# A change to a kernel

A Trainium2 kernel in Tile for eight cores. Each change is traced through the code before it is run; then its result is given, and at the end why.

## The inputs

From the reference program:

~~~python
D_MODEL = 1024
BATCH = 1
SEQ = 1024
DEPTH = 2
GRID_W = 64
ATTN_Q_HEADS = 8
ATTN_KV_HEADS = 2
ATTN_HEAD_DIM = 64
ATTN_WIDTH = ATTN_Q_HEADS * ATTN_HEAD_DIM
ATTN_KV_WIDTH = ATTN_KV_HEADS * ATTN_HEAD_DIM
Q_BLOCK = 128
RET_HEADS = 4
RET_HEAD_DIM = 128
RET_WIDTH = RET_HEADS * RET_HEAD_DIM
RET_CHUNK = 128
N_BRANCHES = 2
ROPE_THETA = 10000.0
EPS = 1e-6
IN_SPLITS = (ATTN_WIDTH, ATTN_KV_WIDTH, ATTN_KV_WIDTH, ATTN_WIDTH,
             RET_WIDTH, RET_WIDTH, RET_WIDTH, RET_WIDTH, N_BRANCHES * D_MODEL)
D_IN = sum(IN_SPLITS)
kernel_name = "hybrid_gqa_retention_gated_encoder"
_drawn_inputs = setup_float32
def setup_float32(seed: int = 0) -> dict:
    key = jax.random.key(0)
    ks = jax.random.split(key, 14)
    f32 = jnp.float32
    x = jax.random.normal(ks[0], (BATCH, SEQ, D_MODEL), f32)
    norm_g = 1.0 + 0.02 * jax.random.normal(ks[1], (DEPTH, D_MODEL), f32)
    w_in = jax.random.normal(ks[2], (DEPTH, D_MODEL, D_IN), f32) * D_MODEL ** -0.5
    attn_q_norm = 1.0 + 0.02 * jax.random.normal(ks[3], (DEPTH, ATTN_HEAD_DIM), f32)
    attn_k_norm = 1.0 + 0.02 * jax.random.normal(ks[4], (DEPTH, ATTN_HEAD_DIM), f32)
    base_logit = jnp.log(2.0 ** (5.0 + jnp.arange(RET_HEADS, dtype=f32)) - 1.0)
    ret_decay_fwd = base_logit[None] + 0.1 * jax.random.normal(ks[5], (DEPTH, RET_HEADS), f32)
    ret_decay_bwd = base_logit[None] + 0.1 * jax.random.normal(ks[6], (DEPTH, RET_HEADS), f32)
    ret_gn_w = 1.0 + 0.02 * jax.random.normal(ks[7], (DEPTH, RET_WIDTH), f32)
    w_branch_attn = jax.random.normal(ks[8], (DEPTH, ATTN_WIDTH, D_MODEL), f32) * ATTN_WIDTH ** -0.5
    w_branch_ret = jax.random.normal(ks[9], (DEPTH, RET_WIDTH, D_MODEL), f32) * RET_WIDTH ** -0.5
    w_out = jax.random.normal(ks[10], (DEPTH, D_MODEL, D_MODEL), f32) * D_MODEL ** -0.5
    final_norm_g = 1.0 + 0.02 * jax.random.normal(ks[11], (D_MODEL,), f32)
    return {"x": x, "norm_g": norm_g, "w_in": w_in, "attn_q_norm": attn_q_norm,
            "attn_k_norm": attn_k_norm, "ret_decay_fwd": ret_decay_fwd,
            "ret_decay_bwd": ret_decay_bwd, "ret_gn_w": ret_gn_w,
            "w_branch_attn": w_branch_attn, "w_branch_ret": w_branch_ret,
            "w_out": w_out, "final_norm_g": final_norm_g}
def setup_float32(seed=0):
    import zlib
    import numpy as np
    out = dict(_drawn_inputs(seed))
    spreads = {}
    factors = {'norm_g': 2.789,
     'attn_q_norm': 8.0,
     'attn_k_norm': 8.0,
     'ret_gn_w': 6.353,
     'final_norm_g': 2.831}
    for name, (base, spread) in spreads.items():
        noise = np.random.default_rng([zlib.crc32(name.encode()), seed]).standard_normal(out[name].shape)
        drawn = base * np.exp(spread * noise) if base else spread * noise
        out[name] = __import__('jax').numpy.asarray(drawn.astype(out[name].dtype))
    for name, factor in factors.items():
        out[name] = (out[name] * factor).astype(out[name].dtype)
    return out
def setup_inputs():
    return {k: jnp.asarray(v).astype(jnp.bfloat16) for k, v in setup_float32(0).items()}
~~~

## The kernel

This version passes the check below. Parts that the changes do not touch are left out, as marked.

~~~python
import numpy as np
from concourse import mybir, bass
from concourse.masks import make_identity
from concourse.libnrt import PhysicalAddress, get_dma_mask_from_physical, logical_to_physical_core_id
F32 = mybir.dt.float32
F16 = mybir.dt.float16
BF16 = mybir.dt.bfloat16
ALU = mybir.AluOpType
ACT = mybir.ActivationFunctionType
AX = mybir.AxisListType
P = 128
NR = 8
EPS = 1e-6
GROUP = [list(range(NR))]
QA, KA, VA, GA, QR, KR, VR, GR, GM = 0, 512, 640, 768, 1280, 1792, 2304, 2816, 3328
OFF_K, OFF_V, OFF_KR, OFF_VR, PAY = 0, 256, 388, 900, 1412
def input_shard_spec():
    return {"x": (None, ("core_a", "core_b"), None)}
def rope_tables():
    s = np.arange(1024)
    row, col = (s // 64).astype(np.float64), (s % 64).astype(np.float64)
    parts = []
    for hd in (64, 128):
        da = hd // 2
        inv = 10000.0 ** (-np.arange(0, da, 2) / da)
        ang = np.stack([row[:, None] * inv, col[:, None] * inv], axis=1)
        c, sn = np.cos(ang), np.sin(ang)
        parts.append(np.stack([c, c], axis=2).reshape(1024, hd))
        parts.append(np.stack([-sn, sn], axis=2).reshape(1024, hd))
    return np.concatenate(parts, axis=1).astype(np.float16)
def kernel(tc, ins, outs):
    nc = tc.nc
    V, S, G, T = nc.vector, nc.scalar, nc.gpsimd, nc.tensor
# ... lines 34 to 39 left out
    def after(d, ins_):
        tc.add_manual_dep(d.ins, ins_.ins.name,
                          mybir.DependencyInfo(mybir.DependencyClass.Sync, mybir.DependencyReason.DATA),
                          reason="load after exchange")
    def ld(out, in_, depth=2):
        d = nc.sync.dma_start(out=out, in_=in_)
        if len(dma_log) >= depth:
            tc.add_manual_dep(d.ins, dma_log[-depth].ins.name,
                              mybir.DependencyInfo(mybir.DependencyClass.Sync, mybir.DependencyReason.DATA),
                              reason="bounded loads in flight")
        dma_log.append(d)
        return d
# ... lines 52 to 62 left out
    ):
        def t1k(shape, name):
            return tp.tile(shape, F16, name=name, tag="t1k", bufs=15)
        def t2k(shape, dt, name):
            return tp.tile(shape, dt, name=name, tag="t2k", bufs=3)
        rope = cp.tile([P, 2, 384], F16, name="rope")
        rk = cp.tile([P, 1], F32, name="rk")
        gn_rows = cp.tile([16, P], BF16, name="gn_rows")
        qkw = cp.tile([P, 2, 2, 64], BF16, name="qkw")
        dec = cp.tile([P, 2, 8], BF16, name="dec")
        gnw = cp.tile([P, 2, 512], BF16, name="gnw")
        fng = cp.tile([P, 1024], BF16, name="fng")
        xb = [sp.tile([P, 1024], BF16, name=f"xb{m}", tag=("tgL", "tgs")[m]) for m in range(2)]
# ... lines 76 to 83 left out
        def wload(src, los, n, tag="w", depth=2, cut=1):
            t = wp.tile([P, 8, 2 * n], BF16, name="wt", tag=tag, bufs=2 if tag == "wkv" else 8)
            v = src.rearrange("(k p) c -> p k c", p=P)
            for k in range(0, 8, 8 // cut):
                for r, lo in enumerate(los):
                    ks = slice(k, k + 8 // cut)
                    ld(t[:, ks, r * n:(r + 1) * n], v[:, ks, bass.ds(lo + par * n, n)], depth)
            return t
        def load_layer(l):
            d = {}
            wi = w_in[l]
            if l == 1:
                d["kv"] = wload(wi, (KA, VA), 64, "wkv")
            d["q"] = wload(wi, (QA, QR), 256, depth=6 if l == 0 else 2, cut=2 - l)
            if l == 0:
                d["kv"] = wload(wi, (KA, VA), 64, "wkv", depth=4)
                nc.sync.dma_start(out=rope[:, 0], in_=rope_d[bass.ds(pid * P, P), :])
                nc.sync.dma_start(out=rope[:, 1], in_=rope_d[bass.ds((pid // 2) * 256 + (1 - par) * P, P), :])
            d["kr"] = wload(wi, (KR, VR), 256, depth=4 if l == 0 else 2, cut=2 - l)
            d["gg"] = wload(wi, (GA, GR), 256)
            for b in range(2):
                d[f"gm{b}"] = wp.tile([P, 8, 512], BF16, name="wt", tag="w")
                for i in range(2):
                    if (l, b, i) not in ((0, 1, 1), (1, 1, 0), (1, 1, 1)):
                        load_gm(l, d, b, i)
            return d
        def load_gm(l, d, b, i):
            v = w_in[l].rearrange("(k p) c -> p k c", p=P)[:, i * 4:i * 4 + 4, bass.ds(GM + b * 1024 + par * 512, 512)]
            return ld(d[f"gm{b}"][:, i * 4:i * 4 + 4, :], v)
        def load_late(l, d, gate):
            if l == 0:
                nc.sync.dma_start(out=gnw[:], in_=ins["ret_gn_w"].rearrange("l d -> (l d)").partition_broadcast(P))
                nc.sync.dma_start(out=fng[:], in_=ins["final_norm_g"][:].partition_broadcast(P))
            first = True
            for nm, src in (("wba", w_ba[l]), ("wbr", w_br[l])):
                t = wp.tile([P, 2, 4, 512], BF16, name="wt", tag="w")
                v = src.rearrange("(k p) c -> p k c", p=P)
                for j, c in ((0, par * 512), (1, (1 - par) * 512)):
                    dd = ld(t[:, j], v[:, :, bass.ds(c, 512)])
                    if first:
                        after(dd, gate)
                    first = False
                d[nm] = t
            for j, c in ((0, par * 512), (1, (1 - par) * 512)):
                t = wp.tile([P, 4, 1024], BF16, name="wt", tag="w")
                for k2 in range(2):
                    ld(t[:, k2 * 2:k2 * 2 + 2], w_o[l][bass.ds(c + k2 * 256, 256), :].rearrange("(k p) c -> p k c", p=P))
                d[f"wo{j}"] = t
        wl = load_layer(0)
        ident32 = cp.tile([P, P], F32, name="ident32")
        ident = cp.tile([P, P], F16, name="ident")
        identb = cp.tile([16, 16], BF16, name="identb")
        mhalf = cp.tile([P, 8], F32, name="mhalf")
        kscale = cp.tile([P, 1], F32, name="kscale")
        wz = cp.tile([P, 512], F16, name="wz")
# ... lines 139 to 141 left out
        iot = sp.tile([P, 8, P], F32, name="iot", tag="AT", bufs=2)
        G.iota(iot[:], pattern=[[-P, 8], [1, P]], base=0, channel_multiplier=-1, allow_small_or_imprecise_dtypes=True)
        make_identity(nc, ident32[:])
        pay = [cp.tile([P, PAY], F16, name=f"pay{l}") for l in range(2)]
        every = cp.tile([P, NR, PAY], F16, name="every")
        qT = cp.tile([P, 8, P], F16, name="qT")
        qrT = cp.tile([P, 4, P], F16, name="qrT")
        ug = cp.tile([P, 2, 512], F16, name="ug")
        tgR = cp.tile([P, 2, 512], F16, name="tgR")
        hTr = cp.tile([P, 1026], F16, name="hTr")
        rsc = cp.tile([P, 2, 2], F32, name="rsc")
        nmz = cp.tile([P, 8, 65], F16, name="nmz")
# ... lines 154 to 159 left out
        def keep_warm(n, pool=None):
            ps = po_.tile([P, 512], F32, name="pso") if pool is None else pool.tile([P, 512], F32, name="psf")
            for _ in range(n):
                T.matmul(ps[:], lhsT=wz[:, 0:P], rhs=wz[:], start=True, stop=True)
        junk1 = cp.tile([P, 1], F32, name="junk1")
        lg = cp.tile([P, 16], F32, name="lg")
        l1 = cp.tile([P, 16], F32, name="l1")
        nlg = cp.tile([P, 16], F32, name="nlg")
        gT = cp.tile([P, 16], F32, name="gT")
        dpos = cp.tile([P, 8, P], F16, name="dpos")
        dneg = cp.tile([P, 8, P], F16, name="dneg")
        dm = cp.tile([P, 2, 4, 2, 2, P], F16, name="dm")
        atab = cp.tile([P, 2, 2, 2, 2, 64], F16, name="atab")
        x = cp.tile([P, 1024], F32, name="x")
        x16 = cp.tile([P, 1024], F16, name="x16")
        ssx = cp.tile([P, 2, 3], F32, name="ssx")
        def make_atab(l, t):
            sc = 0.125 if t == 0 else 1.0
            w_ = qkw[:, t, l, :]
            wv = w_.rearrange("p (a f j) -> p a f j", a=2, f=2)
            for m in range(2):
                V.scalar_tensor_tensor(atab[:, l, t, m, 0, :], rope[:, m, 0:64], sc, w_, ALU.mult, ALU.mult)
                sv = rope[:, m, 64:128].rearrange("p (a f j) -> p a f j", a=2, f=2)
                ov = atab[:, l, t, m, 1, :].rearrange("p (a f j) -> p a f j", a=2, f=2)
                for f in range(2):
                    V.scalar_tensor_tensor(ov[:, :, f, :], sv[:, :, f, :], sc, wv[:, :, 1 - f, :], ALU.mult, ALU.mult)
        def rstd_x(l):
            ms = tp.tile([P, 8], F32, name="ms", bufs=4)
            r = tp.tile([P, 8], F32, name="rs", bufs=4)
            V.scalar_tensor_tensor(ms[:, 0:1], ssx[:, l, 2:3], 1.0 / 1024, ssx[:, l, 0:1], ALU.mult, ALU.add)
            G.tensor_tensor(r[:, 0:1], ms[:, 0:1], mhalf[:, 0:1], ALU.pow)
            return r
        class Masks:
            def __init__(self, l):
                self.l, self.ne, self.nm, self.t = l, 0, 0, []
            def exp(self, n=1):
                for _ in range(n):
                    h, b = divmod(self.ne, 2)
                    i = self.l * 4 + h
                    e = tp.tile([P, 8, P], F16, name="eb" if b else "ef", bufs=2)
                    if b:
                        S.activation(e[:], dneg[:], ACT.Exp, scale=nlg[:, 8 + i:9 + i], bias=kscale[:, 0:1])
                    else:
                        S.activation(e[:], dpos[:], ACT.Exp, scale=lg[:, i:i + 1], bias=kscale[:, 0:1])
                    self.t.append(e)
                    self.ne += 1
            def min(self):
                h = self.nm
                ef, eb = self.t[2 * h:2 * h + 2]
                s, hh = h // 2, h % 2
                for m in range(2):
                    b = m ^ s
                    V.tensor_tensor(dm[:, s, :, m, hh, :], ef[:, b::2, :], eb[:, b::2, :], ALU.min)
                self.nm += 1
        masks = [Masks(l) for l in range(2)]
        def rstd_ms(ss, n, inv):
            ms = tp.tile([P, 8], F32, name="ms", bufs=4)
            r = tp.tile([P, 8], F32, name="rs", bufs=4)
            V.tensor_scalar(ms[:, 0:n], ss, inv, EPS, ALU.mult, ALU.add)
            with tc.high_priority():
                G.tensor_tensor(r[:, 0:n], ms[:, 0:n], mhalf[:, 0:n], ALU.pow)
            return r
# ... lines 222 to 237 left out
        def sumsq(src, ss_col, eng):
            junk = t2k([P, 1024], F16, "junk")
            n = src.shape[-1]
            if eng == "act":
                S.activation(junk[:, 0:n], src, ACT.Square, accum_out=ss_col)
            else:
                V.tensor_tensor_reduce(junk[:, 0:n], src, src, 1.0, 0.0, ALU.mult, ALU.add, ss_col)
        def x_T(pt, src, ks=range(8)):
            for k in ks:
                T.matmul(pt[:, k, :], lhsT=src[:, k * P:(k + 1) * P], rhs=ident[:], start=True, stop=True)
        def x_out(pt, l, dst, cuts):
            dv = dst[:, 0:1024].rearrange("p (k q) -> p k q", k=8)
            for a, b in cuts:
                o = V.tensor_tensor(dv[:, a:b], pt[:, a:b],
                                    gT[:, l * 8 + a:l * 8 + b].unsqueeze(2).to_broadcast([P, b - a, P]), ALU.mult)
            return o
        def rs_half(m, r):
            V.tensor_copy(out=rsc[:, m, 0:1], in_=r)
            V.tensor_scalar(rsc[:, m, 1:2], r, 0.5, None, ALU.mult)
        def each_arm():
            for arm in tc.SwitchCoreId([mybir.EngineType.Pool], n=256):
                lg_ = arm.logical
                r = lg_ % 8
                pd = logical_to_physical_core_id(lg_ - r + (r ^ 1), arm.node_id_4, trn_type="TRN2")
                yield r % 2, arm.pa, PhysicalAddress.from_phys(pd)
        def fused_pair(cc, sem, moves):
            for p_, me, peer in each_arm():
                ts = []
                for k, (dst, src0, src1) in enumerate(moves):
                    n = 8 // len(moves)
                    m0 = ((1 << n) - 1) << (k * n)
                    ts.append(bass.RemoteDMATransfer(
                        dma_engine_mask=m0, src=src0, dst=bass.Dst(dst(p_), rid=me.rid, pnc=me.pnc, write_sem=sem.sem)))
                    ts.append(bass.RemoteDMATransfer(
                        dma_engine_mask=m0 << 8, src=src1, dst=bass.Dst(dst(p_), rid=peer.rid, pnc=peer.pnc, write_sem=sem.sem)))
                cc.remote_dma_fused(ts)
        def to_peer(cc, sem, dst, src):
            for p_, me, peer in each_arm():
                cc.remote_dma(dst, src, remote_sem=sem, pid=peer.pnc, routing_id=peer.rid, dma_engine_mask=0xffff)
        dflat = dec[:].rearrange("p a b -> p (a b)")
        V.tensor_scalar(l1[:], dflat, -1.0, None, ALU.mult)
        V.tensor_tensor(l1[:], l1[:], dflat, ALU.min)
        S.activation(l1[:], l1[:], ACT.Exp)
        S.activation(l1[:], l1[:], ACT.Ln, bias=1.0)
        S.activation(junk1[:], kscale[:], ACT.Exp)
        V.tensor_copy(out=ident[:], in_=ident32[:])
        V.tensor_copy(out=identb[:], in_=ident32[0:16, 0:16])
        gps = pb.tile([P, 16], BF16, name="psb")
        keep_warm(9)
        T.transpose(gps[:], gn_rows[:], identb[:])
        for l in range(2):
            w = wl
            shared = [every[:], qT[:], qrT[:], ug[:], tgR[:], hTr[:]]
            mk = masks[l]
            with tc.collective(replica_groups=GROUP, shared_outs=shared, sems=6) as cc:
                hTp = hTr
                if l == 0:
                    hTo = sp.tile([P, 1026], F16, name="hTo")
                    hTp = sp.tile([P, 1026], F16, name="hTp", tag="goT")
                    ss0 = tp.tile([P, 8], F32, name="ss", bufs=4)
                    ss1 = tp.tile([P, 8], F32, name="ss", bufs=4)
                    pts = [pa.tile([P, 8, P], F32, name="psa") for m in range(2)]
# ... lines 300 to 305 left out
                    sumsq(xb[1][:], ss1[:, 0:1], "act")
                    x_out(pts[1], 0, hTp, ((0, 2), (2, 5), (5, 8)))
                    V.tensor_scalar(lg[:], dflat, 0.0, None, ALU.min)
                    V.tensor_tensor(lg[:], lg[:], l1[:], ALU.subtract)
                    V.tensor_scalar(nlg[:], lg[:], -1.0, None, ALU.mult)
                    r0 = rstd_ms(ss0[:, 0:1], 1, 1.0 / 1024)
                    V.tensor_scalar(dpos[:], iot[:], rk[:, 0:1], 0.0, ALU.add, ALU.max)
                    rs_half(0, r0[:, 0:1])
                    r1 = rstd_ms(ss1[:, 0:1], 1, 1.0 / 1024)
                    V.tensor_scalar(dneg[:], iot[:], rk[:, 0:1], 0.0, ALU.add, ALU.min)
                    rs_half(1, r1[:, 0:1])
                    mk.exp(1)
                    G.tensor_copy(out=x[:], in_=xb[0][:])
                else:
                    keep_warm(2)
                    x_T(pt, x16, range(4, 6))
                    keep_warm(1)
                    x_T(pt, x16, range(6, 8))
                    keep_warm(2)
                    r = rstd_x(0)
                    h_done = x_out(pt, l, hTo, ((4, 6), (6, 8)))
                    V.tensor_copy(out=hTo[:, 1024:1025], in_=r[:, 0:1])
                    V.tensor_tensor(hTo[:, 1025:1026], r[:, 0:1], hTo[:, 1024:1025], ALU.subtract)
                    rs_half(0, r[:, 0:1])
                    for c in range(2):
                        cs = slice(c * 512, c * 512 + 512)
                        V.scalar_tensor_tensor(x[:, cs], po[c][:], 0.5, x[:, cs], ALU.mult, ALU.add)
                    to_peer(cc, cc.sems[4], hTr[:], hTo[:])
                    cc.wait_inc(cc.sems[4], 16, acquire=[hTr[:]])
                    for i in range(2):
                        after(load_gm(1, w, 1, i), h_done)
                hTs = (hTo, hTp)
                def zmm(nm, m, c0, n, ps, ks=range(8)):
                    for k in ks:
                        T.matmul(ps, lhsT=hTs[m][:, k * P:(k + 1) * P], rhs=w[nm][:, k, c0:c0 + n], start=(k == 0), stop=(k == 7))
                py = pay[l]
                if l == 1:
                    G.memset(qT[64:65], 0.0)
                qsT = sp.tile([P, 2, 2, P], F16, name="qsT")
                qsR = sp.tile([P, 2, 2, P], F16, name="qsR")
                ugs = sp.tile([P, 2, 512], F16, name="ugs", tag="mT")
                qro, qrr, kr_ = [None] * 2, [None] * 2, [None] * 2
                def sq_red(z, nh):
                    n = nh * 64
                    sq = t2k([P, 512], F32, "sq")
                    S.activation(sq[:, 0:n].rearrange("p (h d) -> p h d", h=nh), z, ACT.Square)
                    ss = tp.tile([P, 8], F32, name="ss", bufs=4)
                    return sq, ss
                def red_ms(sq, ss, nh):
                    V.tensor_reduce(ss[:, 0:nh], sq[:, 0:nh * 64].rearrange("p (h d) -> p h d", h=nh), AX.X, ALU.add)
                    return rstd_ms(ss[:, 0:nh], nh, 1.0 / 64)
                def q_copy(m, ps):
                    zq = t1k([P, 512], "zk")
                    S.activation(zq[:], ps[:, 0], ACT.Copy, scale=rsc[:, m, 0:1])
                    return zq
                def q_rope(m, zq):
                    qn = t1k([P, 256], "qn")
                    qrr[m] = t1k([P, 256], "krr")
                    rope_rot(qn[:], zq[:, 0:256], atab[:, l, 0, m, 0, :], atab[:, l, 0, m, 1, :], 4, 64)
                    rope_rot(qrr[m][:], zq[:, 256:512], rope[:, m, 128:256], rope[:, m, 256:384], 2, P)
                    return qn
                def q_scale(m, qn, rs):
                    qro[m] = t1k([P, 256], "qro")
                    V.tensor_tensor(
                        qro[m][:].rearrange("p (h d) -> p h d", h=4), qn[:].rearrange("p (h d) -> p h d", h=4),
                        rs[:, 0:4].unsqueeze(2).to_broadcast([P, 4, 64]), ALU.mult)
                def q_T(m):
                    pt = pb.tile([P, 4, P], F16, name="psb")
                    for h in range(2):
                        T.transpose(pt[:, 2 + h, :], qro[m][:, h * P:(h + 1) * P], ident[:])
                    for h in range(2):
                        T.transpose(pt[:, h, :], qrr[m][:, h * P:(h + 1) * P], ident[:])
                    V.tensor_copy(out=qsT[:, m], in_=pt[:, 2:4, :])
                    return S.copy(qsR[:, m], pt[:, 0:2, :])
                def kr_copy(m, ps):
                    zr = t1k([P, 256], "zr")
                    S.activation(zr[:], ps[:, 0, 0:256], ACT.Copy, scale=rsc[:, m, 0:1])
                    S.activation(py[:, OFF_VR + m * 256:OFF_VR + (m + 1) * 256], ps[:, 0, 256:512], ACT.Copy,
                                 scale=rsc[:, m, 0:1])
                    kr_[m] = t1k([P, 256], "krr")
                    return zr
                def kr_rope(m, zr):
                    rope_rot(kr_[m][:], zr[:], rope[:, m, 128:256], rope[:, m, 256:384], 2, P)
                def kr_T():
                    pt = pb.tile([P, 2, 2, P], F16, name="psb")
                    for m in range(2):
                        for h in range(2):
                            T.transpose(pt[:, m, h, :], kr_[m][:, h * P:(h + 1) * P], ident[:])
                    return S.copy(py[:, OFF_KR:OFF_KR + 512].rearrange("p (m g q) -> p m g q", m=2, g=2), pt[:])
                def gg_out(m, ps):
                    th = t2k([P, 512], F32, "th")
                    S.activation(th[:], ps[:], ACT.Tanh, scale=rsc[:, m, 1:2])
                    V.scalar_tensor_tensor(ugs[:, m], th[:], 1.0, ps[:], ALU.add, ALU.mult)
                def qslot():
                    return pa.tile([P, 2, 512], F32, name="psa")
                kps = po_.tile([P, 512], F32, name="pso")
                zk = t1k([P, 2, 128], "zk")
                def k_sq():
                    for m in range(2):
                        S.activation(zk[:, m], kps[:, m * P:(m + 1) * P], ACT.Copy, scale=rsc[:, m, 0:1])
                    r_ = sq_red(zk[:, :, 0:64], 2)
                    G.tensor_copy(out=py[:, OFF_V:OFF_V + 132].rearrange("p (m c) -> p m c", m=2)[:, :, 0:64], in_=zk[:, :, 64:128])
                    return r_
                def k_rope():
                    kn = t1k([P, 2, 64], "kn")
                    for m in range(2):
                        rope_rot(kn[:, m], zk[:, m, 0:64], atab[:, l, 1, m, 0, :], atab[:, l, 1, m, 1, :], 1, 64)
                    return kn
                def k_out():
                    kro = t1k([P, 2, 64], "kro")
                    V.tensor_tensor(kro[:], kn[:], rsk[:, 0:2].unsqueeze(2).to_broadcast([P, 2, 64]), ALU.mult)
                    return kro
                def k_send():
                    pt = pb.tile([P, 4, P], F16, name="psb")
                    T.transpose(pt[:, 0, :], kro[:].rearrange("p m d -> p (m d)"), ident[:])
                    for m in range(2):
                        S.copy(py[0:64, OFF_K + m * P:OFF_K + (m + 1) * P], pt[m * 64:(m + 1) * 64, 0, :])
                    with tc.high_priority():
                        return cc.remote_dma_broadcast_einops(every[:, :, 0:OFF_KR], py[:, 0:OFF_KR], remote_sem=cc.sems[0],
                                                              repeat="R p f -> S p R f")
                def q_sq(zq):
                    return sq_red(zq[:, 0:256].rearrange("p (h d) -> p h d", h=4), 4)
                if l == 0:
                    q0, q1 = qslot(), qslot()
                    for ks in (range(0, 4), range(4, 8)):
                        zmm("q", 0, 0, 512, q0[:, 0], ks)
                        zmm("q", 1, 0, 512, q1[:, 0], ks)
                    zq0 = q_copy(0, q0)
                    sq0 = q_sq(zq0)
                    zq1 = q_copy(1, q1)
                    sq1 = q_sq(zq1)
                    for m in range(2):
                        zmm("kv", m, 0, 128, kps[:, m * P:(m + 1) * P])
                    make_atab(0, 0)
                    rq0 = red_ms(*sq0, 4)
                    qn0 = q_rope(0, zq0)
                    sk = k_sq()
                    mk.exp(1)
                    q_scale(0, qn0, rq0)
                    rsk = red_ms(*sk, 2)
                    make_atab(0, 1)
                    kn = k_rope()
                    kro = k_out()
                    mk.exp(1)
                else:
                    q0 = qslot()
                    zmm("kv", 0, 0, 128, kps[:, 0:128])
                    zmm("q", 0, 0, 512, q0[:, 0])
                    zq0 = q_copy(0, q0)
                    sq0 = q_sq(zq0)
                    V.tensor_tensor(rsc[:, 1, 0:1], hTr[:, 1024:1025], hTr[:, 1025:1026], ALU.add)
                    V.tensor_scalar(rsc[:, 1, 1:2], rsc[:, 1, 0:1], 0.5, None, ALU.mult)
                    zmm("kv", 1, 0, 128, kps[:, 128:256])
                    sk = k_sq()
                    rq0 = red_ms(*sq0, 4)
                    qn0 = q_rope(0, zq0)
                    rsk = red_ms(*sk, 2)
                    kn = k_rope()
                    kro = k_out()
                    q1 = qslot()
                    zmm("q", 1, 0, 512, q1[:, 0])
                    q_scale(0, qn0, rq0)
                    zq1 = q_copy(1, q1)
                    sq1 = q_sq(zq1)
                r0_ = qslot()
                zmm("kr", 0, 0, 512, r0_[:, 0])
                zr0 = kr_copy(0, r0_)
                r1_ = qslot()
                zmm("kr", 1, 0, 512, r1_[:, 0], range(0, 3))
                if l == 1:
                    inca = k_send()
                    mk.exp(1)
                    rq1 = red_ms(*sq1, 4)
                    qn1 = q_rope(1, zq1)
                    zmm("kr", 1, 0, 512, r1_[:, 0], range(3, 7))
                    q_T(0)
                    q_scale(1, qn1, rq1)
                else:
                    q_T(0)
                    rq1 = red_ms(*sq1, 4)
                    qn1 = q_rope(1, zq1)
                    mk.min()
                    zmm("kr", 1, 0, 512, r1_[:, 0], range(3, 7))
                    q_scale(1, qn1, rq1)
                    inca = k_send()
                    mk.exp(2)
                zmm("kr", 1, 0, 512, r1_[:, 0], range(7, 8))
                kr_rope(0, zr0)
                zr1 = kr_copy(1, r1_)
                if l == 0:
                    mk.min()
                    mk.exp(1)
                kr_rope(1, zr1)
                g0_ = pf.tile([P, 512], F32, name="psf")
                zmm("gg", 0, 0, 512, g0_[:], range(0, 4))
                q_done = q_T(1)
                if l == 0:
                    after(load_gm(l, w, 1, 1), q_done)
                with tc.high_priority():
                    fused_pair(cc, cc.sems[1], [
                        (lambda p_: qT[0:64, p_ * 4:p_ * 4 + 2, :], qsT[0:64, 0], qsT[0:64, 1]),
                        (lambda p_: qT[0:64, p_ * 4 + 2:p_ * 4 + 4, :], qsT[64:128, 0], qsT[64:128, 1]),
                        (lambda p_: qrT[:, p_ * 2, :], qsR[:, 0, 0], qsR[:, 1, 0]),
                        (lambda p_: qrT[:, p_ * 2 + 1, :], qsR[:, 0, 1], qsR[:, 1, 1])])
                zmm("gg", 0, 0, 512, g0_[:], range(4, 8))
                gate = kr_T()
                mk.min()
                gg_out(0, g0_)
                if l == 0:
                    mk.exp(1)
                g1_ = pf.tile([P, 512], F32, name="psf")
                zmm("gg", 1, 0, 512, g1_[:])
                mk.exp(1)
                with tc.high_priority():
                    incb = cc.remote_dma_broadcast_einops(every[:, :, OFF_KR:PAY], py[:, OFF_KR:PAY], remote_sem=cc.sems[5],
                                                          repeat="R p f -> S p R f")
                cc.wait_inc(cc.sems[0], inca, acquire=[every[:, :, 0:OFF_KR]])
                cc.wait_inc(cc.sems[1], 16, acquire=[qT[:], qrT[:]])
                cc.wait_inc(cc.sems[5], incb, acquire=[every[:, :, OFF_KR:PAY]])
                load_late(l, w, gate)
                if l == 0:
                    wl = load_layer(1)
                ev = every
                goT = sp.tile([P, 8, P], F16, name="goT", tag="goT")
                goa = sp.tile([P, 512], F16, name="goa")
                tgL = sp.tile([P, 2, 512], F16, name="tgL", tag="tgL")
                tgs = sp.tile([P, 2, 512], F16, name="tgs", tag="tgs")
                def qk1(g, h):
                    ps = pa.tile([P, 2, 512], F32, name="psa")
                    for j in range(2):
                        T.matmul(ps[:, j], lhsT=qT[:, g * 4 + h, :],
                                 rhs=ev[:, g + 4 * j:g + 4 * j + 3:2, OFF_K:OFF_K + 256], start=True, stop=True)
                    V.tensor_reduce(nmz[:, g * 4 + h, 64:65], ps[:], AX.XY, ALU.max, negate=True)
                def nm_T(g):
                    pt = pb.tile([P, 4, P], F16, name="psb")
                    for h in range(4):
                        T.transpose(pt[0:65, h, :], nmz[:, g * 4 + h, :], ident[:])
                    V.tensor_copy(out=qT[64:65, g * 4:g * 4 + 4, :], in_=pt[64:65])
                PT = [None, None]
                def qk2(g, bs):
                    if PT[g] is None:
                        PT[g] = sp.tile([P, 4, 2, 4, P], F16, name="PT", tag="PT", bufs=2)
                    for b in bs:
                        j, m = b // 2, b % 2
                        ps = pf.tile([P, 512], F32, name="psf")
                        o = OFF_K + m * P
                        T.matmul(ps[:], lhsT=ev[:, 2 * j + g, o:o + P],
                                 rhs=qT[:, g * 4:g * 4 + 4, :], start=True, stop=True)
                        S.activation(PT[g][:, j, m].rearrange("p h q -> p (h q)"), ps[:], ACT.Exp)
                def av(g):
                    poa = po_.tile([P, 4, 65], F32, name="pso") if g == 0 else pa.tile([P, 4, 65], F32, name="psa")
                    for h in range(4):
                        for j in range(4):
                            for m in range(2):
                                o = OFF_V + m * 66
                                T.matmul(poa[:, (0, 2, 1, 3)[h], :], lhsT=PT[g][:, j, m, h, :], rhs=ev[:, 2 * j + g, o:o + 65],
                                         start=(j == 0 and m == 0), stop=(j == 3 and m == 1))
                    return poa
                def av_out(g, poa):
                    rec = tp.tile([P, 4, 1], F32, name="rec")
                    V.reciprocal(rec[:], poa[:, :, 64:65])
                    oa = t1k([P, 4, 64], "oa")
                    V.tensor_tensor(oa[:], poa[:, :, 0:64], rec[:].to_broadcast([P, 4, 64]), ALU.mult)
                    V.scalar_tensor_tensor(goa[:, g * 256:(g + 1) * 256], oa[:].rearrange("p h d -> p (h d)"),
                                           rsc[:, 0, 0:1], ug[:, g, 0:256], ALU.mult, ALU.mult)
                def goa_T(g):
                    pt = pb.tile([P, 2, P], F16, name="psb")
                    for k in range(2):
                        T.transpose(pt[:, k, :], goa[:, g * 256 + k * P:g * 256 + (k + 1) * P], ident[:])
                    S.copy(goT[:, g * 2:g * 2 + 2, :], pt[:])
                ATs = [None, None]
                def ret_s(s, jj):
                    if ATs[s] is None:
                        ATs[s] = sp.tile([P, 4, 2, 2, P], F16, name="AT", tag="AT", bufs=2)
                    pr = pa.tile([P, 2, 2, 2, P], F32, name="psa")
                    for j2 in range(2):
                        j = jj * 2 + j2
                        for m in range(2):
                            for hh in range(2):
                                o = OFF_KR + (m * 2 + hh) * P
                                T.matmul(pr[:, j2, m, hh, :], lhsT=ev[:, 2 * j + s, o:o + P], rhs=qrT[:, s * 2 + hh, :],
                                         start=True, stop=True)
                    return pr
                def ret_m(s, jj, pr):
                    V.tensor_tensor(ATs[s][:, jj * 2:jj * 2 + 2], pr[:], dm[:, s, jj * 2:jj * 2 + 2], ALU.mult)
                def ret_av(s, por):
                    for hh in range(2):
                        for j in range(4):
                            for m in range(2):
                                o = OFF_VR + m * 256 + hh * P
                                T.matmul(por[:, s * 2 + hh, :], lhsT=ATs[s][:, j, m, hh, :], rhs=ev[:, 2 * j + s, o:o + P],
                                         start=(j == 0 and m == 0), stop=(j == 3 and m == 1))
                def gm_out(m, b, ps):
                    S.activation((tgL, tgs)[m][:, b], ps[:], ACT.Tanh, scale=rsc[:, m, 1:2])
                qk1(0, 0)
                qk1(0, 1)
                ps = po_.tile([P, 512], F32, name="pso")
                zmm("gm0", 1, 0, 512, ps[:], range(0, 4))
                qk1(0, 2)
                zmm("gm0", 1, 0, 512, ps[:], range(4, 8))
                gm_out(1, 0, ps)
                qk1(0, 3)
                gg_out(1, g1_)
                fused_pair(cc, cc.sems[2], [(lambda p_: ug[:, p_, :], ugs[:, 0], ugs[:, 1])])
                cc.wait_inc(cc.sems[2], 16, acquire=[ug[:]])
                ps = po_.tile([P, 512], F32, name="pso")
                zmm("gm1", 1, 0, 512, ps[:], range(0, 3))
                nm_T(0)
                qk1(1, 0)
                zmm("gm1", 1, 0, 512, ps[:], range(3, 4))
                qk2(0, (0, 1))
                qk1(1, 1)
                zmm("gm1", 1, 0, 512, ps[:], range(4, 6))
                qk2(0, (2, 3))
                qk1(1, 2)
                zmm("gm1", 1, 0, 512, ps[:], range(6, 8))
                qk2(0, (4, 5))
                qk1(1, 3)
                qk2(0, (6, 7))
                gm_out(1, 1, ps)
                to_peer(cc, cc.sems[3], tgR[:], tgs[:])
                cc.wait_inc(cc.sems[3], 16, acquire=[tgR[:]])
                mk.min()
                pr00 = ret_s(0, 0)
                nm_T(1)
# ... lines 631 to 641 left out
                por = po_.tile([P, 4, P], F32, name="pso")
# ... lines 643 to 646 left out
                ugw = sp.tile([P, 4, P], F16, name="ugw")
                if l == 0:
                    V.tensor_scalar(gnw[:], gnw[:], 0.5, None, ALU.mult)
                G.tensor_tensor(ugw[:].rearrange("p (s h) c -> p s (h c)", s=2), ug[:, :, 256:512],
                                gnw[:, l, :].rearrange("p (s c) -> p s c", s=2), ALU.mult)
                gmp = pf.tile([P, 512], F32, name="psf")
                zmm("gm0", 0, 0, 512, gmp[:], range(0, 3))
                ret_av(1, por)
                nx = masks[1] if l == 0 else None
                if l == 0:
                    make_atab(1, 1)
                    make_atab(1, 0)
                orr = t2k([P, 4, P], F32, "orr")
                S.copy(orr[:], por[:])
                poa1 = av(1)
                zmm("gm0", 0, 0, 512, gmp[:], range(3, 8))
                gor = sp.tile([P, 4, P], F16, name="gor")
                bst = tp.tile([P, 4, 6], F32, name="bst")
                mv = tp.tile([P, 4, 2], F32, name="mv")
# ... lines 666 to 668 left out
                if l == 0:
                    nx.exp(1)
                goa_T(1)
                gm_out(0, 0, gmp)
                for h in range(4):
                    V.bn_aggr(mv[:, h, :], bst[:, h, :])
                rr = rstd_ms(mv[:, :, 1], 4, 1.0)
# ... lines 676 to 678 left out
                rr2 = tp.tile([P, 4], F32, name="rr2")
                V.tensor_scalar(rr2[:], rr[:, 0:4], rsc[:, 0, 0:1], None, ALU.mult)
                V.tensor_tensor(gor[:], yr[:], rr2[:].unsqueeze(2).to_broadcast([P, 4, P]), ALU.mult)
                pa_t, pr_t = [None] * 2, [None] * 2
                def branch(nm, c, ks=range(4)):
                    i = 0 if nm == "wba" else 1
                    if ks[0] == 0:
                        (pa_t, pr_t)[i][c] = (pf, pa)[i].tile([P, 512], F32, name=("psf", "psa")[i])
                    for k in ks:
                        T.matmul((pa_t, pr_t)[i][c][:], lhsT=goT[:, 4 * i + k, :], rhs=w[nm][:, c, k, :],
                                 start=(k == 0), stop=(k == 3))
                gmq = po_.tile([P, 512], F32, name="pso")
                zmm("gm1", 0, 0, 512, gmq[:], range(0, 2))
                branch("wba", 1)
                branch("wba", 0)
                tg = (tgL, tgR)
                m0 = [t1k([P, 512], "m0") for c in range(2)]
                m1 = [t1k([P, 512], "m1") for c in range(2)]
# ... lines 697 to 699 left out
                pt = pb.tile([P, 4, P], F16, name="psb")
# ... lines 701 to 711 left out
                mT = sp.tile([P, 8, P], F16, name="mT", tag="mT")
                po = [pf.tile([P, 512], F32, name="psf") for c in range(2)]
                ptm = pb.tile([P, 8, P], F16, name="psb")
                def merge(c, a, b):
                    cs = slice(a * P, b * P)
                    V.scalar_tensor_tensor(m1[c][:, cs], tg[c][:, 1, cs], 1.0, pr_t[c][:, cs], ALU.add, ALU.mult)
                    V.tensor_tensor(mm[c][:, cs], m0[c][:, cs], m1[c][:, cs], ALU.add)
                def merge_T(c, a, b):
                    for k in range(a, b):
                        T.transpose(ptm[:, c * 4 + k, :], mm[c][:, k * P:(k + 1) * P], ident[:])
                    S.copy(mT[:, c * 4 + a:c * 4 + b, :], ptm[:, c * 4 + a:c * 4 + b, :])
                def w_out(c, o, ks=range(4)):
                    cs = slice(o * 512, o * 512 + 512)
                    for k in ks:
                        T.matmul(po[o][:], lhsT=mT[:, c * 4 + k, :], rhs=w[f"wo{c}"][:, k, cs],
                                 start=(c == 1 and k == 0), stop=(c == 0 and k == 3))
# ... lines 728 to 739 left out
                if l == 0:
                    pt = pa.tile([P, 8, P], F32, name="psa")
                    nx.min()
                    hTo = sp.tile([P, 1026], F16, name="hTo")
                xo = x16 if l == 0 else x
                def x_add(a, b, col):
                    c = a // 512
                    V.scalar_tensor_tensor(xo[:, a:b], po[c][:, a - c * 512:b - c * 512], 0.5, x[:, a:b], ALU.mult, ALU.add)
                    sumsq(xo[:, a:b], ssx[:, l, col:col + 1], "dve" if col == 2 else "act")
# ... lines 749 to 760 left out
        ysend = sp.tile([P, 1024], BF16, name="ysend", tag="tgL")
        xf = sp.tile([P, 1024], F32, name="xf", tag="AT", bufs=2)
# ... lines 763 to 769 left out
        yr_ = [wp.tile([P, 7, b - a], BF16, name="yr_", tag="w") for a, b in cuts]
        with tc.collective(replica_groups=GROUP, shared_outs=[t[:] for t in yr_], sems=4) as cc:
            for arm in tc.SwitchCoreId([mybir.EngineType.Pool], n=256):
# ... lines 773 to 780 left out
                else:
                    cnt = sum(bin(k).count("1") for k in masks_[1:])
                    cc.wait_entry_barrier(synchronizes=[t[:] for t in yr_])
                    for t, sem in zip(yr_, cc.sems):
                        cc.wait_inc(sem, cnt, acquire=[t[:]])
        ov = outs[0][0].rearrange("(r p) c -> p r c", p=P)
        with tc.If(pid < 1):
# ... lines 788 to 791 left out
~~~

## The check

Each version is built for the chip and then run in the instruction-level simulator with its race detector on. The run must end, and the outputs must be finite and agree with the reference within bounds. A version can fail by a data race, a semaphore race, a deadlock, NaN or inf, wrong values, a read of memory that it has not written, or a refusal by the build. The simulator fills memory that was never written with NaN and refuses most reads of bytes that still belong to an earlier tile. Tile gives a tile its slot at its first write; tiles of one tag take their slots in the order in which the code first writes them, while other ready work may be reordered; a deadlock over slots is found when the kernel is built.

## Change 1, to the kernel above

~~~diff
--- before.py
+++ after.py
@@ -100,11 +100,11 @@
                 nc.sync.dma_start(out=rope[:, 0], in_=rope_d[bass.ds(pid * P, P), :])
                 nc.sync.dma_start(out=rope[:, 1], in_=rope_d[bass.ds((pid // 2) * 256 + (1 - par) * P, P), :])
             d["kr"] = wload(wi, (KR, VR), 256, depth=4 if l == 0 else 2, cut=2 - l)
-            d["gg"] = wload(wi, (GA, GR), 256)
+            d["gg"] = wload(wi, (GA, GR), 256, depth=4 if l == 0 else 2)
             for b in range(2):
                 d[f"gm{b}"] = wp.tile([P, 8, 512], BF16, name="wt", tag="w")
                 for i in range(2):
-                    if (l, b, i) not in ((0, 1, 1), (1, 1, 0), (1, 1, 1)):
+                    if (l, b, i) == (0, 0, 0) or (l, b) == (1, 0):
                         load_gm(l, d, b, i)
             return d
         def load_gm(l, d, b, i):
@@ -112,6 +112,8 @@
             return ld(d[f"gm{b}"][:, i * 4:i * 4 + 4, :], v)
         def load_late(l, d, gate):
             if l == 0:
+                after(load_gm(l, d, 1, 0), gate)
+                load_gm(l, d, 1, 1)
                 nc.sync.dma_start(out=gnw[:], in_=ins["ret_gn_w"].rearrange("l d -> (l d)").partition_broadcast(P))
                 nc.sync.dma_start(out=fng[:], in_=ins["final_norm_g"][:].partition_broadcast(P))
             first = True
@@ -289,11 +291,11 @@
             w = wl
             shared = [every[:], qT[:], qrT[:], ug[:], tgR[:], hTr[:]]
             mk = masks[l]
-            with tc.collective(replica_groups=GROUP, shared_outs=shared, sems=6) as cc:
+            with tc.collective(replica_groups=GROUP, shared_outs=shared, sems=7) as cc:
                 hTp = hTr
                 if l == 0:
                     hTo = sp.tile([P, 1026], F16, name="hTo")
-                    hTp = sp.tile([P, 1026], F16, name="hTp", tag="goT")
+                    hTp = sp.tile([P, 1026], F16, name="hTp")
                     ss0 = tp.tile([P, 8], F32, name="ss", bufs=4)
                     ss1 = tp.tile([P, 8], F32, name="ss", bufs=4)
                     pts = [pa.tile([P, 8, P], F32, name="psa") for m in range(2)]
@@ -341,8 +343,7 @@
                 py = pay[l]
                 if l == 1:
                     G.memset(qT[64:65], 0.0)
-                qsT = sp.tile([P, 2, 2, P], F16, name="qsT")
-                qsR = sp.tile([P, 2, 2, P], F16, name="qsR")
+                qs = sp.tile([P, 2, 4, P], F16, name="qs")
                 ugs = sp.tile([P, 2, 512], F16, name="ugs", tag="mT")
                 qro, qrr, kr_ = [None] * 2, [None] * 2, [None] * 2
                 def sq_red(z, nh):
@@ -375,8 +376,7 @@
                         T.transpose(pt[:, 2 + h, :], qro[m][:, h * P:(h + 1) * P], ident[:])
                     for h in range(2):
                         T.transpose(pt[:, h, :], qrr[m][:, h * P:(h + 1) * P], ident[:])
-                    V.tensor_copy(out=qsT[:, m], in_=pt[:, 2:4, :])
-                    return S.copy(qsR[:, m], pt[:, 0:2, :])
+                    return S.copy(qs[:, m], pt[:])
                 def kr_copy(m, ps):
                     zr = t1k([P, 256], "zr")
                     S.activation(zr[:], ps[:, 0, 0:256], ACT.Copy, scale=rsc[:, m, 0:1])
@@ -438,15 +438,17 @@
                         zmm("kv", m, 0, 128, kps[:, m * P:(m + 1) * P])
                     make_atab(0, 0)
                     rq0 = red_ms(*sq0, 4)
+                    make_atab(0, 1)
+                    rq1 = red_ms(*sq1, 4)
                     qn0 = q_rope(0, zq0)
                     sk = k_sq()
                     mk.exp(1)
                     q_scale(0, qn0, rq0)
                     rsk = red_ms(*sk, 2)
-                    make_atab(0, 1)
                     kn = k_rope()
                     kro = k_out()
-                    mk.exp(1)
+                    qn1 = q_rope(1, zq1)
+                    q_scale(1, qn1, rq1)
                 else:
                     q0 = qslot()
                     zmm("kv", 0, 0, 128, kps[:, 0:128])
@@ -467,12 +469,14 @@
                     q_scale(0, qn0, rq0)
                     zq1 = q_copy(1, q1)
                     sq1 = q_sq(zq1)
+                r0_, r1_ = None, None
                 r0_ = qslot()
                 zmm("kr", 0, 0, 512, r0_[:, 0])
-                zr0 = kr_copy(0, r0_)
-                r1_ = qslot()
-                zmm("kr", 1, 0, 512, r1_[:, 0], range(0, 3))
+                g0_ = pf.tile([P, 512], F32, name="psf")
                 if l == 1:
+                    zr0 = kr_copy(0, r0_)
+                    r1_ = qslot()
+                    zmm("kr", 1, 0, 512, r1_[:, 0], range(0, 3))
                     inca = k_send()
                     mk.exp(1)
                     rq1 = red_ms(*sq1, 4)
@@ -480,36 +484,40 @@
                     zmm("kr", 1, 0, 512, r1_[:, 0], range(3, 7))
                     q_T(0)
                     q_scale(1, qn1, rq1)
+                    zmm("kr", 1, 0, 512, r1_[:, 0], range(7, 8))
+                    kr_rope(0, zr0)
+                    zr1 = kr_copy(1, r1_)
+                    kr_rope(1, zr1)
+                    zmm("gg", 0, 0, 512, g0_[:], range(0, 4))
+                    q_done = q_T(1)
                 else:
+                    r1_ = qslot()
+                    zmm("kr", 1, 0, 512, r1_[:, 0], range(0, 2))
                     q_T(0)
-                    rq1 = red_ms(*sq1, 4)
-                    qn1 = q_rope(1, zq1)
+                    zr0 = kr_copy(0, r0_)
+                    zmm("kr", 1, 0, 512, r1_[:, 0], range(2, 6))
+                    inca = k_send()
+                    mk.exp(1)
+                    zmm("kr", 1, 0, 512, r1_[:, 0], range(6, 8))
+                    kr_rope(0, zr0)
+                    zr1 = kr_copy(1, r1_)
+                    zmm("gg", 0, 0, 512, g0_[:], range(0, 4))
+                    q_done = q_T(1)
+                    kr_rope(1, zr1)
+                    mk.exp(1)
                     mk.min()
-                    zmm("kr", 1, 0, 512, r1_[:, 0], range(3, 7))
-                    q_scale(1, qn1, rq1)
-                    inca = k_send()
-                    mk.exp(2)
-                zmm("kr", 1, 0, 512, r1_[:, 0], range(7, 8))
-                kr_rope(0, zr0)
-                zr1 = kr_copy(1, r1_)
-                if l == 0:
                     mk.min()
-                    mk.exp(1)
-                kr_rope(1, zr1)
-                g0_ = pf.tile([P, 512], F32, name="psf")
-                zmm("gg", 0, 0, 512, g0_[:], range(0, 4))
-                q_done = q_T(1)
-                if l == 0:
-                    after(load_gm(l, w, 1, 1), q_done)
+                    after(load_gm(l, w, 0, 1), q_done)
                 with tc.high_priority():
                     fused_pair(cc, cc.sems[1], [
-                        (lambda p_: qT[0:64, p_ * 4:p_ * 4 + 2, :], qsT[0:64, 0], qsT[0:64, 1]),
-                        (lambda p_: qT[0:64, p_ * 4 + 2:p_ * 4 + 4, :], qsT[64:128, 0], qsT[64:128, 1]),
-                        (lambda p_: qrT[:, p_ * 2, :], qsR[:, 0, 0], qsR[:, 1, 0]),
-                        (lambda p_: qrT[:, p_ * 2 + 1, :], qsR[:, 0, 1], qsR[:, 1, 1])])
+                        (lambda p_: qT[0:64, p_ * 4:p_ * 4 + 2, :], qs[0:64, 0, 2:4], qs[0:64, 1, 2:4]),
+                        (lambda p_: qT[0:64, p_ * 4 + 2:p_ * 4 + 4, :], qs[64:128, 0, 2:4], qs[64:128, 1, 2:4]),
+                        (lambda p_: qrT[:, p_ * 2, :], qs[:, 0, 0], qs[:, 1, 0]),
+                        (lambda p_: qrT[:, p_ * 2 + 1, :], qs[:, 0, 1], qs[:, 1, 1])])
                 zmm("gg", 0, 0, 512, g0_[:], range(4, 8))
                 gate = kr_T()
-                mk.min()
+                if l == 1:
+                    mk.min()
                 gg_out(0, g0_)
                 if l == 0:
                     mk.exp(1)
@@ -597,34 +605,40 @@
                                          start=(j == 0 and m == 0), stop=(j == 3 and m == 1))
                 def gm_out(m, b, ps):
                     S.activation((tgL, tgs)[m][:, b], ps[:], ACT.Tanh, scale=rsc[:, m, 1:2])
+                if l == 0:
+                    mk.exp(1)
                 qk1(0, 0)
                 qk1(0, 1)
+                if l == 0:
+                    mk.exp(1)
                 ps = po_.tile([P, 512], F32, name="pso")
                 zmm("gm0", 1, 0, 512, ps[:], range(0, 4))
                 qk1(0, 2)
                 zmm("gm0", 1, 0, 512, ps[:], range(4, 8))
                 gm_out(1, 0, ps)
+                to_peer(cc, cc.sems[3], tgR[:, 0], tgs[:, 0])
+                cc.wait_inc(cc.sems[3], 16, acquire=[tgR[:, 0]])
                 qk1(0, 3)
                 gg_out(1, g1_)
                 fused_pair(cc, cc.sems[2], [(lambda p_: ug[:, p_, :], ugs[:, 0], ugs[:, 1])])
                 cc.wait_inc(cc.sems[2], 16, acquire=[ug[:]])
                 ps = po_.tile([P, 512], F32, name="pso")
-                zmm("gm1", 1, 0, 512, ps[:], range(0, 3))
+                zmm("gm0", 0, 0, 512, ps[:], range(0, 3))
                 nm_T(0)
                 qk1(1, 0)
-                zmm("gm1", 1, 0, 512, ps[:], range(3, 4))
+                zmm("gm0", 0, 0, 512, ps[:], range(3, 4))
                 qk2(0, (0, 1))
                 qk1(1, 1)
-                zmm("gm1", 1, 0, 512, ps[:], range(4, 6))
+                zmm("gm0", 0, 0, 512, ps[:], range(4, 6))
                 qk2(0, (2, 3))
                 qk1(1, 2)
-                zmm("gm1", 1, 0, 512, ps[:], range(6, 8))
+                zmm("gm0", 0, 0, 512, ps[:], range(6, 8))
                 qk2(0, (4, 5))
                 qk1(1, 3)
                 qk2(0, (6, 7))
-                gm_out(1, 1, ps)
-                to_peer(cc, cc.sems[3], tgR[:], tgs[:])
-                cc.wait_inc(cc.sems[3], 16, acquire=[tgR[:]])
+                gm_out(0, 0, ps)
+                if l == 0:
+                    mk.min()
                 mk.min()
                 pr00 = ret_s(0, 0)
                 nm_T(1)
@@ -650,7 +664,7 @@
                 G.tensor_tensor(ugw[:].rearrange("p (s h) c -> p s (h c)", s=2), ug[:, :, 256:512],
                                 gnw[:, l, :].rearrange("p (s c) -> p s c", s=2), ALU.mult)
                 gmp = pf.tile([P, 512], F32, name="psf")
-                zmm("gm0", 0, 0, 512, gmp[:], range(0, 3))
+                zmm("gm1", 1, 0, 512, gmp[:], range(0, 3))
                 ret_av(1, por)
                 nx = masks[1] if l == 0 else None
                 if l == 0:
@@ -659,7 +673,7 @@
                 orr = t2k([P, 4, P], F32, "orr")
                 S.copy(orr[:], por[:])
                 poa1 = av(1)
-                zmm("gm0", 0, 0, 512, gmp[:], range(3, 8))
+                zmm("gm1", 1, 0, 512, gmp[:], range(3, 8))
                 gor = sp.tile([P, 4, P], F16, name="gor")
                 bst = tp.tile([P, 4, 6], F32, name="bst")
                 mv = tp.tile([P, 4, 2], F32, name="mv")
@@ -669,7 +683,9 @@
                 if l == 0:
                     nx.exp(1)
                 goa_T(1)
-                gm_out(0, 0, gmp)
+                gm_out(1, 1, gmp)
+                to_peer(cc, cc.sems[6], tgR[:, 1], tgs[:, 1])
+                cc.wait_inc(cc.sems[6], 16, acquire=[tgR[:, 1]])
                 for h in range(4):
                     V.bn_aggr(mv[:, h, :], bst[:, h, :])
                 rr = rstd_ms(mv[:, :, 1], 4, 1.0)
~~~

### Trace

1. Hunks in order.
 - `d["gg"]`: load depth 4 in layer 0. `load_layer` now issues only gm0 half 0 for layer 0, and gm0 whole for layer 1.
 - `load_late`: layer 0 gm1 halves 0 and 1, the first tied to `gate`.
 - `sems=7`; `hTp` leaves tag `goT`, its own 2052-byte slot.
 - `qsT` and `qsR` become `qs` [P,2,4,P]; `q_T` makes one ScalarE copy.
 - Layer 0 q section: `make_atab(0, 1)`, `red_ms(*sq1)`, `q_rope(1)`, `q_scale(1)` earlier; one `exp` fewer there.
 - kr section split by layer: `g0_` allocated earlier, kr ranges re-cut, gm0 half 1 loaded after `q_done`, fused source slices renamed.
 - Mask exps and mins moved in layer 0.
 - gm0 for m=0 swaps place with gm1 for m=1; `tgR` sent in halves on sems[3] and sems[6].

2. Weight loads. Does every half get written before it is read? Layer 0: (0,0,0) in `load_layer`; (0,0,1) in `after(load_gm(l, w, 0, 1), q_done)`; (0,1,0) and (0,1,1) in `load_late`. Layer 1: (1,0,0) and (1,0,1) in `load_layer`, gm1 still in `after(load_gm(1, w, 1, i), h_done)`. The first reader, `zmm("gm0", 1, ...)`, follows all the layer 0 ones in the code. All four halves exist in each layer.

3. Slots of tag `w`, 8 of them. First writes in layer 0: q, kr, gg, gm0, gm1, wba, wbr, one wo, then the ninth, the other wo, which needs q's slot; q's matmuls precede. The order is unchanged, since gm1 still comes fifth. Layer 1: q takes kr's slot, kr takes gg's, gg takes gm0's (released earlier now, at `zmm("gm0", 0, ...)`), gm0 takes wba's, released after `branch("wba", 0)`. No layer 0 weight load sits behind these on the printed queue.

4. Could gm0 half 1 waiting on `q_done` block a load that `q_done` needs? `q_done` is the ScalarE copy of `q_T(1)`. It needs the q weights and rope; PE work before it needs kr and gg. All of those are traced in `load_layer`, ahead of the gated load. The gm1 gate is `kr_T()`, which needs kr only. Depth 4 for gg merely points at `dma_log[-4]`, an older load. No cycle.

5. `hTp`. The swap puts `zmm("gm1", 1, 0, 512, gmp[:], ...)` late, reading `hTs[1]` in layer 0. Had `hTp` still shared `goT`, a write of goT ahead of that matmul would need a slot the matmul still holds. The new tile has its own tag, so it can live that long. In layer 1 `hTp` is `hTr`, a constant tile.

6. Space, since a 2052-byte slot is added. Weights: 8×8192 + 2×2048 = 69632. `cp`, printed tiles: about 67600, the largest `every` 22592, `dm` 8192, `pay` 5648. `tp`: t1k 15360, t2k 6144, masks 8192, small ones about 700. `sp` before: PT 16384, AT 8192, tgL, tgs, mT and goT about 8196, hTo 2052, q buffers 2048, goa, ugw and gor 3072, so about 39950. Sum about 207500 before and 209550 after. The Trainium skill's SBUF page gives about 208 KiB usable, 212992. Roughly 3400 bytes remain on the printed tiles. Pool settings and some tiles are left out, so this is a fit on what is printed, with some risk.

7. `qs` layout. `pt` slots 0:2 hold the retention heads, 2:4 the attention heads. `S.copy(qs[:, m], pt[:])` keeps that. `qs[0:64, 0, 2:4]` is the old `qsT[0:64, 0]`, [64,2,128]; `qs[:, 1, 1]` is the old `qsR[:, 1, 1]`. Both m are written by the two `q_T` calls before the fused transfer. ScalarE may read fp16 from PSUM and write SBUF.

8. Layer 0 names. `qn1`, `rq1` and `qro[1]` come from the q section; `atab[:, 0, 0, 1]` is filled by `make_atab(0, 0)`, which loops m. k reads `atab[:, 0, 1]`, filled by `make_atab(0, 1)` before `k_rope`. `kro` is set before `k_send`. `kr_[0]` and `kr_[1]` are written by `kr_rope` before `kr_T`. In layer 1 `rq1` and `qn1` are set in the `l == 1` arm.

9. Small rings. `rs` and `ms` have four slots: r0, r1, rq0, rq1, then rsk reuses a finished one (`rs_half(0, ...)` has consumed r0). `ss` likewise: ss0, ss1, sq0's, sq1's, then k's. `t2k` with three: sq1 is now reduced before k's `sq` is used up, which only eases it. `t1k`: simultaneously held before `q_T(0)` are kro, qrr and qro for both m, and a few temporaries; rope_rot's own are partly left out. Slots come from a free pool, 15 for `t1k`.

10. Masks, layer 0. Exps: head 1, after `k_sq` 2, `l == 0` arm 3 and 4, then min 0 and min 1. After `gate`: 5; after gg for m=1: 6; before `qk1(0, 0)`: 7; after `qk1(0, 1)`: 8; then min 2 and min 3. Tags ef and eb have two slots each: the third ef (exp 5) reuses min 0's, already traced. Eight exps and four mins, all before `ret_s(0, 0)` and the later products. `nx` exps come after. Layer 1: the same exp and min calls remain, the mid one guarded by `if l == 1`.

11. PSUM. kr m=1 ranges are 0-2, 2-6, 6-8 in layer 0 and 0-3, 3-7, 7-8 in layer 1; gm0 m=0 is 0-3, 3-4, 4-6, 6-8; gm1 m=1 is 0-3, 3-8. Each has one start at k=0 and one stop at k=7. The transposes between write tiles of another pool, hence other banks, so a start there clears nothing of the open group. `r0_` and `r1_` replace q0 and q1, both drained by `q_copy`. `ps` is drained by `gm_out(0, 0, ps)` before `por` takes a slot; `gmp` by `gm_out(1, 1, gmp)`.

12. tgL's first write is now earlier. Its slot held xb[0] in layer 0, whose last printed reader is `G.tensor_copy(out=x[:], in_=xb[0][:])`, long before. In layer 1 it held the previous tgL, read in the previous merge. tgs half 1 is written by `gm_out(1, 1, gmp)` before its send.

13. Split exchange. sems[3] carries `tgR[:, 0]`, sems[6] carries `tgR[:, 1]`; each gets one remote DMA and one wait for 16, so no two transfers share a count. Index 6 is valid with `sems=7`; sems[0], [1], [2], [4], [5] are other traffic. The halves are disjoint bytes of a declared `shared_outs` tile. Is the second wait before the reader? `merge` reads `tg[c][:, 1, cs]`, traced after the sems[6] acquire, and half 0 is acquired earlier still. Could the earlier sems[3] wait on GpSimd lock a pair? Each core traces its send ahead of its wait, and the send needs only gm0 and `rsc`, so neither core needs the other's later sends.

14. Nothing found leads to a fault. The riskiest new access is the late read of `hTp` by gm1 for m=1, closed by `hTp = sp.tile([P, 1026], F16, name="hTp")` without the goT tag; next is the half send of tgR, closed by its own sems[6] wait. The residual doubt is space and left-out lines. Forecast: the version should pass.

Verdict before the run: it passes the check (chance of passing: 85 in 100).

### Result

The version passed the check.

## Why change 1 passed

A near version deadlocked:

~~~text
concourse.bass_interp.DeadlockException: Deadlock detected!
Tile goT_803 (needed by I-1515, InstTensorCopy from kernel.py::583) is waiting for a slot of tag 'goT' (without tag= or offset=, a tile's tag is its name) of pool 'work' (bufs=1); all of that tag's slots are held by hTp_228.
Tile psf_1552 (needed by I-1553, InstMatmult from kernel.py::342) is waiting for a slot of tag 'psf' (without tag= or offset=, a tile's tag is its name) of pool 'psf' (bufs=2); all of that tag's slots are held by psf_1543, psf_1546.
[cut]
~~~

From that version to this one:

~~~diff
--- before.py
+++ after.py
@@ -296,5 +296,5 @@
                 if l == 0:
                     hTo = sp.tile([P, 1026], F16, name="hTo")
-                    hTp = sp.tile([P, 1026], F16, name="hTp", tag="goT")
+                    hTp = sp.tile([P, 1026], F16, name="hTp")
                     ss0 = tp.tile([P, 8], F32, name="ss", bufs=4)
                     ss1 = tp.tile([P, 8], F32, name="ss", bufs=4)
~~~

The riskiest place is `hTp`, the transposed input of the peer's rows. In layer 0 its last read used to be `zmm("gm1", 1, 0, 512, ps[:], ...)`, beside the first `qk2` calls. The change moves that read to `zmm("gm1", 1, 0, 512, gmp[:], ...)`, after `ugw`. A tile keeps its slot until its last access is done, here `hTp`'s last read, and a tag with one slot serves one live tile.

`hTp = sp.tile([P, 1026], F16, name="hTp")`, without `tag="goT"`, gives it a slot of its own, so `goT` can be written first.

The near version differs only in that line. Its message says that `goT_803`, needed by the copy I-1515, waits for the one `goT` slot, held by `hTp_228`. Counted from the hunk headers, line 583 is the `S.copy` in `goa_T`; the call is likely `goa_T(0)`, in left-out lines. The matmul I-1553, by the same count the one in `zmm` (line 342), waits for a `psf` slot, both held. In the printed code `hTp`'s last reader is the late gm1 product, which would have freed it, and the two `psf` holders likely need work behind the blocked copy; the cut message does not name that link.

In the kernel before the change the shared tag was safe, because `hTp`'s reads all came earlier. The deciding rule is from the message and the code. The build found it, so no program resulted.

On a chip. No chip run of this version is shown, and a pass in the simulator leaves that open.

The trace in hindsight. The forecast was right. Step 5 decided it: it named the late gm1 read and the separate tag.

False steps:
- Step 4, "needs `kr` only": `kr_T()` also needs the `rope` tables and `rsc`, and its transposes follow the gg matmuls on TensorE. All come from earlier work.
- Step 13, "sems[3] wait on GpSimd": a plain `cc.wait_inc` executes nothing; later uses of the acquired half wait. "needs only gm0 and `rsc`" also omits `hTs[1]`, which in layer 1 is `hTr`, sent by the peer on sems[4].

Step 6's sum recounts (about 209500 of about 208 KiB), but left-out tiles and pools remained; the pass settles that it fits. Step 9 rested partly on `rope_rot`, left out; the pass settles its slots in the build.

To carry over. When a change moves a tile's last read later, check which other tile shares its tag and whether that tile's first write now comes before the read; with one slot, and where the read cannot go ahead of that write, give one of them its own tag or the shared tag a second slot, and recount the space.
